# Host-side program construction and the kernel entry point rearranged

A Trainium2 kernel in raw Bass, reviewed for correctness before it was run.

## The reference

~~~python
import math
import jax, jax.numpy as jnp
from jax import lax
import numpy as np
D_MODEL = 1024
BATCH = 1
SEQ = 512
DEPTH = 2
CHUNK = 64
N_MIXERS = 2
N_A = (DEPTH + 1) // 2
N_B = DEPTH // 2
D_RNN = D_MODEL
RG_BLOCKS = 4
RG_BW = D_RNN // RG_BLOCKS
CONV_W = 4
RG_C = 8.0
SB_HEADS = 16
SB_HEAD_DIM = D_MODEL // SB_HEADS
Q_BLOCK = 128
D_FF = int(math.ceil(8 * D_MODEL / 3 / 256) * 256)
RMS_EPS = 1e-6
def _rmsnorm(x, g):
    x32 = x.astype(jnp.float32)
    y = x32 * lax.rsqrt(jnp.mean(x32 * x32, axis=-1, keepdims=True) + RMS_EPS)
    return (y * g.astype(jnp.float32)).astype(x.dtype)
def _causal_depthwise_conv(x, w, b):
    c = x.shape[-1]
    y = lax.conv_general_dilated(
        x, w.astype(x.dtype)[:, None, :], window_strides=(1,),
        padding=[(CONV_W - 1, 0)], dimension_numbers=("NWC", "WIO", "NWC"),
        feature_group_count=c)
    return y + b.astype(x.dtype)
def _linear_scan(a, u):
    def combine(l, r):
        a_l, b_l = l
        a_r, b_r = r
        return a_l * a_r, a_r * b_l + b_r
    _, h = lax.associative_scan(combine, (a, u), axis=1)
    return h
def _rglru_mixer(h, w_in, conv_w, conv_b, w_r, b_r, w_i, b_i, lam, w_out):
    bsz, s, _ = h.shape
    proj = h @ w_in.astype(h.dtype)
    gate_br, x_br = proj[..., :D_RNN], proj[..., D_RNN:]
    gate = jax.nn.gelu(gate_br, approximate=True)
    xc = _causal_depthwise_conv(x_br, conv_w, conv_b)
    xg = xc.reshape(bsz, s, RG_BLOCKS, RG_BW).astype(jnp.float32)
    r = jax.nn.sigmoid(jnp.einsum("bsnc,ncd->bsnd", xg, w_r.astype(jnp.float32)).reshape(bsz, s, D_RNN)
                       + b_r.astype(jnp.float32))
    i = jax.nn.sigmoid(jnp.einsum("bsnc,ncd->bsnd", xg, w_i.astype(jnp.float32)).reshape(bsz, s, D_RNN)
                       + b_i.astype(jnp.float32))
    log_a = RG_C * r * jax.nn.log_sigmoid(lam.astype(jnp.float32))
    a = jnp.exp(log_a)
    mult = jnp.sqrt(jnp.maximum(-jnp.expm1(2.0 * log_a), 0.0))
    u = mult * (i * xc.astype(jnp.float32))
    hs = _linear_scan(a, u)
    y = (hs * gate.astype(jnp.float32)).astype(h.dtype)
    return y @ w_out.astype(h.dtype)
def _stick_breaking_attention(q, k, v):
    bsz, nh, s, dh = q.shape
    nq = s // Q_BLOCK
    scale = 1.0 / math.sqrt(dh)
    k32 = k.astype(jnp.float32)
    v32 = v.astype(jnp.float32)
    key_pos = jnp.arange(s)
    q_blocks = q.reshape(bsz, nh, nq, Q_BLOCK, dh).transpose(2, 0, 1, 3, 4)
    starts = jnp.arange(nq) * Q_BLOCK
    def block(args):
        qb, start = args
        z = jnp.einsum("bhqd,bhkd->bhqk", qb.astype(jnp.float32), k32) * scale
        q_pos = start + jnp.arange(Q_BLOCK)
        mask = key_pos[None, :] < q_pos[:, None]
        log_beta = jax.nn.log_sigmoid(z)
        log_1m = jnp.where(mask, jax.nn.log_sigmoid(-z), 0.0)
        suffix = lax.cumsum(log_1m, axis=3, reverse=True) - log_1m
        wts = jnp.where(mask, jnp.exp(log_beta + suffix), 0.0)
        return jnp.einsum("bhqk,bhkd->bhqd", wts, v32)
    out = lax.map(block, (q_blocks, starts))
    return out.transpose(1, 2, 0, 3, 4).reshape(bsz, nh, s, dh).astype(q.dtype)
def _sb_mixer(h, w_qkv, w_out):
    bsz, s, _ = h.shape
    qkv = (h @ w_qkv.astype(h.dtype)).reshape(bsz, s, 3, SB_HEADS, SB_HEAD_DIM)
    qkv = qkv.transpose(2, 0, 3, 1, 4)
    o = _stick_breaking_attention(qkv[0], qkv[1], qkv[2])
    o = o.transpose(0, 2, 1, 3).reshape(bsz, s, D_MODEL)
    return o @ w_out.astype(h.dtype)
def _swiglu(h, w_gate, w_up, w_down):
    g = h @ w_gate.astype(h.dtype)
    u = h @ w_up.astype(h.dtype)
    return (jax.nn.silu(g) * u) @ w_down.astype(h.dtype)
def first_inputs(seed: int = 0) -> dict:
    key = jax.random.key(seed)
    ks = jax.random.split(key, 20)
    f32 = jnp.float32
    def nrm(k, shape, fan_in):
        return jax.random.normal(k, shape, f32) * (fan_in ** -0.5)
    a0 = jax.random.uniform(ks[10], (N_A, D_RNN), f32, 0.9, 0.999)
    base = a0 ** (1.0 / RG_C)
    lam = jnp.log(base) - jnp.log1p(-base)
    return {
        "x": jax.random.normal(ks[0], (BATCH, SEQ, D_MODEL), f32),
        "norm_mix_g": 1.0 + 0.02 * jax.random.normal(ks[1], (DEPTH, D_MODEL), f32),
        "norm_ffn_g": 1.0 + 0.02 * jax.random.normal(ks[2], (DEPTH, D_MODEL), f32),
        "a_w_in": nrm(ks[3], (N_A, D_MODEL, 2 * D_RNN), D_MODEL),
        "a_conv_w": nrm(ks[4], (N_A, CONV_W, D_RNN), CONV_W),
        "a_conv_b": 0.01 * jax.random.normal(ks[5], (N_A, D_RNN), f32),
        "a_w_r": nrm(ks[6], (N_A, RG_BLOCKS, RG_BW, RG_BW), RG_BW),
        "a_b_r": 0.01 * jax.random.normal(ks[7], (N_A, D_RNN), f32),
        "a_w_i": nrm(ks[8], (N_A, RG_BLOCKS, RG_BW, RG_BW), RG_BW),
        "a_b_i": 0.01 * jax.random.normal(ks[9], (N_A, D_RNN), f32),
        "a_lambda": lam,
        "a_w_out": nrm(ks[11], (N_A, D_RNN, D_MODEL), D_RNN),
        "b_w_qkv": nrm(ks[12], (N_B, D_MODEL, 3 * D_MODEL), D_MODEL),
        "b_w_out": nrm(ks[13], (N_B, D_MODEL, D_MODEL), D_MODEL),
        "ffn_w_gate": nrm(ks[14], (DEPTH, D_MODEL, D_FF), D_MODEL),
        "ffn_w_up": nrm(ks[15], (DEPTH, D_MODEL, D_FF), D_MODEL),
        "ffn_w_down": nrm(ks[16], (DEPTH, D_FF, D_MODEL), D_FF),
        "final_g": 1.0 + 0.02 * jax.random.normal(ks[17], (D_MODEL,), f32),
    }
def first_block(x, norm_mix_g, norm_ffn_g, a_w_in, a_conv_w, a_conv_b, a_w_r, a_b_r,
              a_w_i, a_b_i, a_lambda, a_w_out, b_w_qkv, b_w_out,
              ffn_w_gate, ffn_w_up, ffn_w_down, final_g):
    for layer in range(DEPTH):
        h = _rmsnorm(x, norm_mix_g[layer])
        if layer % N_MIXERS == 0:
            j = layer // N_MIXERS
            mix = _rglru_mixer(h, a_w_in[j], a_conv_w[j], a_conv_b[j], a_w_r[j], a_b_r[j],
                               a_w_i[j], a_b_i[j], a_lambda[j], a_w_out[j])
        else:
            j = layer // N_MIXERS
            mix = _sb_mixer(h, b_w_qkv[j], b_w_out[j])
        x = x + mix
        h = _rmsnorm(x, norm_ffn_g[layer])
        x = x + _swiglu(h, ffn_w_gate[layer], ffn_w_up[layer], ffn_w_down[layer])
    return _rmsnorm(x, final_g)
DEPTH_2 = 1
GRID_W = 64
HEAD_DIM = 64
NA_HEADS = 8
NA_KH_MAX = 8
NA_KW = 16
NA_QBLK = 16
NA_BAND = 2 * NA_KW
NA_W = NA_HEADS * HEAD_DIM
GQA_HEADS = 8
GQA_KV_HEADS = 2
GQA_QBLK = 128
ROPE_THETA = 10000.0
GQA_Q_W = GQA_HEADS * HEAD_DIM
GQA_KV_W = GQA_KV_HEADS * HEAD_DIM
MEM_TOKENS = 256
MEM_HEADS = 4
MEM_HEAD_DIM = 128
MEM_W = MEM_HEADS * MEM_HEAD_DIM
N_BRANCH = 3
BRANCH_WIDTH = 512
GATE_W = N_BRANCH * D_MODEL
IN_W = 3 * NA_W + GQA_Q_W + 2 * GQA_KV_W + MEM_W + GATE_W
N_EXPERTS = 16
EC_CAPACITY_FACTOR = 2
D_FF_EXPERT = 1024
LN_EPS = 1e-5
DN_ALPHA = (2 * DEPTH_2) ** 0.25
DN_BETA = (8 * DEPTH_2) ** -0.25
NEG_INF = -1e30
def _split_points():
    sizes = (NA_W, NA_W, NA_W, GQA_Q_W, GQA_KV_W, GQA_KV_W, MEM_W)
    return tuple(int(v) for v in np.cumsum(sizes))
def layer_norm(x, g, b):
    xf = x.astype(jnp.float32)
    mu = jnp.mean(xf, axis=-1, keepdims=True)
    var = jnp.mean(jnp.square(xf - mu), axis=-1, keepdims=True)
    return ((xf - mu) * lax.rsqrt(var + LN_EPS) * g.astype(jnp.float32) + b.astype(jnp.float32)).astype(x.dtype)
def rms_norm(x, g):
    xf = x.astype(jnp.float32)
    ms = jnp.mean(jnp.square(xf), axis=-1, keepdims=True)
    return (xf * lax.rsqrt(ms + RMS_EPS) * g.astype(jnp.float32)).astype(x.dtype)
def axial_rope_tables(seq_len):
    t = jnp.arange(seq_len)
    row = (t // GRID_W).astype(jnp.float32)
    col = (t % GRID_W).astype(jnp.float32)
    half = HEAD_DIM // 2
    inv = ROPE_THETA ** (-jnp.arange(0, half, 2, dtype=jnp.float32) / half)
    ang = jnp.concatenate([row[:, None] * inv, col[:, None] * inv], axis=-1)
    return jnp.cos(ang), jnp.sin(ang)
def apply_rope(x, cos, sin):
    xf = x.astype(jnp.float32)
    x1, x2 = xf[..., 0::2], xf[..., 1::2]
    c, s = cos[None, :, None, :], sin[None, :, None, :]
    out = jnp.stack([x1 * c - x2 * s, x1 * s + x2 * c], axis=-1).reshape(x.shape)
    return out.astype(x.dtype)
def neighbourhood_attention(q, k, v, rpb):
    S, H, dh = q.shape
    rows = S // GRID_W
    kh = min(NA_KH_MAX, rows)
    ncb = GRID_W // NA_QBLK
    qg = q.reshape(rows, ncb, NA_QBLK, H, dh)
    kg = k.reshape(rows, GRID_W, H, dh)
    vg = v.reshape(rows, GRID_W, H, dh)
    r = jnp.arange(rows)
    row_start = jnp.clip(r - kh // 2, 0, rows - kh)
    key_rows = row_start[:, None] + jnp.arange(kh)
    cb = jnp.arange(ncb)
    band_start = jnp.clip(cb * NA_QBLK - NA_KW // 2, 0, GRID_W - NA_BAND)
    key_cols = band_start[:, None] + jnp.arange(NA_BAND)
    ri = key_rows[:, None, :, None]
    ci = key_cols[None, :, None, :]
    k_blk = kg[ri, ci]
    v_blk = vg[ri, ci]
    qcol = cb[:, None] * NA_QBLK + jnp.arange(NA_QBLK)
    col_start = jnp.clip(qcol - NA_KW // 2, 0, GRID_W - NA_KW)
    kc = key_cols[:, None, :]
    in_win = (kc >= col_start[:, :, None]) & (kc < col_start[:, :, None] + NA_KW)
    dr = key_rows - r[:, None]
    dc = jnp.clip(kc - qcol[:, :, None] + NA_KW - 1, 0, 2 * NA_KW - 2)
    bias = rpb[:, (dr + NA_KH_MAX - 1)[:, None, None, :, None], dc[None, :, :, None, :]]
    scores = jnp.einsum('rcqhd,rckwhd->hrcqkw', qg, k_blk,
                        preferred_element_type=jnp.float32) * (1.0 / math.sqrt(dh))
    scores = jnp.where(in_win[None, None, :, :, None, :], scores + bias.astype(jnp.float32), NEG_INF)
    p = jax.nn.softmax(scores, axis=(-2, -1))
    out = jnp.einsum('hrcqkw,rckwhd->rcqhd', p.astype(v.dtype), v_blk)
    return out.reshape(S, H * dh)
def gqa_attention(q, k, v, q_gain, k_gain, cos, sin):
    q = apply_rope(rms_norm(q, q_gain), cos, sin)
    k = apply_rope(rms_norm(k, k_gain), cos, sin)
    B, S, Hq, dh = q.shape
    hkv = k.shape[2]
    grp = Hq // hkv
    nblk = S // GQA_QBLK
    qb = q.reshape(B, nblk, GQA_QBLK, hkv, grp, dh).transpose(1, 0, 3, 4, 2, 5)
    scale = 1.0 / math.sqrt(dh)
    def block(qi):
        s = jnp.einsum('bkgqd,bskd->bkgqs', qi, k, preferred_element_type=jnp.float32) * scale
        p = jax.nn.softmax(s, axis=-1)
        return jnp.einsum('bkgqs,bskd->bqkgd', p.astype(v.dtype), v)
    out = lax.map(block, qb)
    return out.transpose(1, 0, 2, 3, 4, 5).reshape(B, S, Hq * dh)
def memory_attention(q, mk, mv):
    B, S, H, dm = q.shape
    s = jnp.einsum('bshd,bmhd->bhsm', q, mk, preferred_element_type=jnp.float32) * (1.0 / math.sqrt(dm))
    p = jax.nn.softmax(s, axis=-1)
    return jnp.einsum('bhsm,bmhd->bshd', p.astype(mv.dtype), mv).reshape(B, S, H * dm)
def expert_choice_ffn(x, w_router, w_gate_up, w_down):
    B, T, D = x.shape
    cap = EC_CAPACITY_FACTOR * T // N_EXPERTS
    logits = jnp.einsum('btd,de->bte', x, w_router, preferred_element_type=jnp.float32)
    aff = jax.nn.softmax(logits, axis=-1)
    gate, idx = lax.top_k(jnp.swapaxes(aff, 1, 2), cap)
    bidx = jnp.arange(B)[:, None, None]
    xs = x[bidx, idx]
    h = jnp.einsum('becd,edf->becf', xs, w_gate_up)
    hg, hu = jnp.split(h, 2, axis=-1)
    ye = jnp.einsum('becf,efd->becd', jax.nn.silu(hg) * hu, w_down)
    ye = ye * gate[..., None].astype(ye.dtype)
    return jnp.zeros_like(x).at[bidx, idx].add(ye)
def second_inputs(seed: int = 0) -> dict:
    key = jax.random.key(seed)
    ks = jax.random.split(key, 20)
    def nrm(k, shape, scale):
        return jax.random.normal(k, shape, jnp.float32) * scale
    return {
        "x": nrm(ks[0], (BATCH, SEQ, D_MODEL), 1.0),
        "mem": nrm(ks[1], (BATCH, MEM_TOKENS, D_MODEL), 1.0),
        "w_in": nrm(ks[2], (DEPTH_2, D_MODEL, IN_W), D_MODEL ** -0.5),
        "b_gate": nrm(ks[3], (DEPTH_2, GATE_W), 0.1),
        "na_rpb": nrm(ks[4], (DEPTH_2, NA_HEADS, 2 * NA_KH_MAX - 1, 2 * NA_KW - 1), 0.05),
        "gqa_q_gain": 1.0 + nrm(ks[5], (DEPTH_2, HEAD_DIM), 0.1),
        "gqa_k_gain": 1.0 + nrm(ks[6], (DEPTH_2, HEAD_DIM), 0.1),
        "w_mem_kv": nrm(ks[7], (DEPTH_2, D_MODEL, 2 * MEM_W), D_MODEL ** -0.5),
        "w_branch": nrm(ks[8], (DEPTH_2, N_BRANCH, BRANCH_WIDTH, D_MODEL), BRANCH_WIDTH ** -0.5),
        "w_out": nrm(ks[9], (DEPTH_2, D_MODEL, D_MODEL), D_MODEL ** -0.5 * DN_BETA),
        "ln1_g": 1.0 + nrm(ks[10], (DEPTH_2, D_MODEL), 0.1),
        "ln1_b": nrm(ks[11], (DEPTH_2, D_MODEL), 0.02),
        "w_router": nrm(ks[12], (DEPTH_2, D_MODEL, N_EXPERTS), D_MODEL ** -0.5),
        "w_gate_up": nrm(ks[13], (DEPTH_2, N_EXPERTS, D_MODEL, 2 * D_FF_EXPERT), D_MODEL ** -0.5),
        "w_down": nrm(ks[14], (DEPTH_2, N_EXPERTS, D_FF_EXPERT, D_MODEL), D_FF_EXPERT ** -0.5 * DN_BETA),
        "ln2_g": 1.0 + nrm(ks[15], (DEPTH_2, D_MODEL), 0.1),
        "ln2_b": nrm(ks[16], (DEPTH_2, D_MODEL), 0.02),
    }
def second_block(x, mem, w_in, b_gate, na_rpb, gqa_q_gain, gqa_k_gain, w_mem_kv, w_branch, w_out,
              ln1_g, ln1_b, w_router, w_gate_up, w_down, ln2_g, ln2_b):
    B, S, D = x.shape
    M = mem.shape[1]
    cos, sin = axial_rope_tables(S)
    for l in range(DEPTH_2):
        z = jnp.einsum('bsd,df->bsf', x, w_in[l])
        q_na, k_na, v_na, q_g, k_g, v_g, q_m, gate_logits = jnp.split(z, _split_points(), axis=-1)
        rpb = na_rpb[l]
        y_na = lax.map(lambda qkv: neighbourhood_attention(qkv[0], qkv[1], qkv[2], rpb),
                       (q_na.reshape(B, S, NA_HEADS, HEAD_DIM),
                        k_na.reshape(B, S, NA_HEADS, HEAD_DIM),
                        v_na.reshape(B, S, NA_HEADS, HEAD_DIM)))
        y_gqa = gqa_attention(q_g.reshape(B, S, GQA_HEADS, HEAD_DIM),
                              k_g.reshape(B, S, GQA_KV_HEADS, HEAD_DIM),
                              v_g.reshape(B, S, GQA_KV_HEADS, HEAD_DIM),
                              gqa_q_gain[l], gqa_k_gain[l], cos, sin)
        mkv = jnp.einsum('bmd,df->bmf', mem, w_mem_kv[l])
        mk, mv = jnp.split(mkv, 2, axis=-1)
        y_mem = memory_attention(q_m.reshape(B, S, MEM_HEADS, MEM_HEAD_DIM),
                                 mk.reshape(B, M, MEM_HEADS, MEM_HEAD_DIM),
                                 mv.reshape(B, M, MEM_HEADS, MEM_HEAD_DIM))
        branches = jnp.stack([y_na, y_gqa, y_mem], axis=2)
        proj = jnp.einsum('bsgk,gkd->bsgd', branches, w_branch[l])
        gates = jax.nn.sigmoid(gate_logits + b_gate[l]).reshape(B, S, N_BRANCH, D)
        merged = jnp.sum(gates * proj, axis=2)
        mix = jnp.einsum('bsd,de->bse', merged, w_out[l])
        x = layer_norm(DN_ALPHA * x + mix, ln1_g[l], ln1_b[l])
        ffn = expert_choice_ffn(x, w_router[l], w_gate_up[l], w_down[l])
        x = layer_norm(DN_ALPHA * x + ffn, ln2_g[l], ln2_b[l])
    return x
def setup_inputs(seed=0):
    out = dict(first_inputs(seed))
    for name, value in second_inputs(seed + 1).items():
        if name != "x":
            out[name + "_2"] = value
    return out
def reference(
    x, norm_mix_g, norm_ffn_g, a_w_in, a_conv_w, a_conv_b, a_w_r, a_b_r, a_w_i, a_b_i, a_lambda,
    a_w_out, b_w_qkv, b_w_out, ffn_w_gate, ffn_w_up, ffn_w_down, final_g, mem_2, w_in_2,
    b_gate_2, na_rpb_2, gqa_q_gain_2, gqa_k_gain_2, w_mem_kv_2, w_branch_2, w_out_2, ln1_g_2,
    ln1_b_2, w_router_2, w_gate_up_2, w_down_2, ln2_g_2, ln2_b_2,
):
    x = first_block(
        x, norm_mix_g, norm_ffn_g, a_w_in, a_conv_w, a_conv_b, a_w_r, a_b_r, a_w_i, a_b_i,
        a_lambda, a_w_out, b_w_qkv, b_w_out, ffn_w_gate, ffn_w_up, ffn_w_down, final_g,
    )
    return second_block(
        x, mem_2, w_in_2, b_gate_2, na_rpb_2, gqa_q_gain_2, gqa_k_gain_2, w_mem_kv_2,
        w_branch_2, w_out_2, ln1_g_2, ln1_b_2, w_router_2, w_gate_up_2, w_down_2, ln2_g_2,
        ln2_b_2,
    )
_drawn_inputs = setup_inputs
def setup_inputs(seed=0):
    import zlib
    import numpy as np
    out = dict(_drawn_inputs(seed))
    spreads = {}
    factors = {'norm_mix_g': 2.92,
     'a_b_r': 8.0,
     'a_b_i': 8.0,
     'b_gate_2': 8.0,
     'na_rpb_2': 29.273,
     'gqa_q_gain_2': 8.0,
     'gqa_k_gain_2': 8.0,
     'ln2_b_2': 2.75}
    for name, (base, spread) in spreads.items():
        noise = np.random.default_rng([zlib.crc32(name.encode()), seed]).standard_normal(out[name].shape)
        drawn = base * np.exp(spread * noise) if base else spread * noise
        out[name] = __import__('jax').numpy.asarray(drawn.astype(out[name].dtype))
    for name, factor in factors.items():
        out[name] = (out[name] * factor).astype(out[name].dtype)
    return out
~~~

## The kernel before

This version passed the check below.

Parts that the change does not touch are left out, as marked.

~~~python
import math
from contextlib import ExitStack
import numpy as np
import concourse.bass as bass
from concourse import mybir
F = mybir.dt.float32
R = mybir.dt.float32r
B16 = mybir.dt.bfloat16
ALU = mybir.AluOpType
ACT = mybir.ActivationFunctionType
AX = mybir.AxisListType
T = 512
D = 1024
DC = 8
FF = 2816
FH = 11
ALPHA = 2.0 ** 0.25
RMS_EPS = 1e-6
LN_EPS = 1e-5
NRAW = 7
NSPL = 3
AHEAD = 2
NE = 16
CAP = 64
NSLOT = 12
VEC = {}
# ... lines 27 to 32 left out
NVEC = _at
CST = {}
# ... lines 35 to 39 left out
NCST = _at
# ... lines 41 to 91 left out
def program(nc, I, OUT, plan, stop=None):
    ctx = ExitStack()
    rec = []
    with ctx:
        def sb(name, shape, dt=F, cx=None):
            return (cx or ctx).enter_context(nc.sbuf_tensor(name, shape, dt))
        def sem(name):
            return ctx.enter_context(nc.semaphore(name))
        Q = Queues({e: sem("s_" + e) for e in ("pe", "act", "dve", "pool")})
        PS = ctx.enter_context(nc.psum_tensor("PS", [128, 8, 512], F))
        X = sb("X", [128, DC, T])
        V = sb("V", [128, NVEC])
        C = sb("C", [128, NCST])
        RS = sb("RS", [128, T])
        ST = sb("ST", [128, T])
        SQ = sb("SQ", [128, 2, T])
        SA = sb("SA", [128, T])
        LC = sb("LC", [128, 16])
        WRT = sb("WRT", [128, DC, NE])
        AF = sb("AF", [128, 4 * NE])
        PO = sb("PO", [128, 4 * NE])
        SM = sb("SM", [128, 16])
        dense = ExitStack()
        HH = sb("HH", [128, DC, T], R, dense)
        HL = sb("HL", [128, DC, T], R, dense)
        RAW = [sb(f"RAW{i}", [128, 1024], F, dense) for i in range(NRAW)]
        WH = [sb(f"WH{i}", [128, 1024], R, dense) for i in range(NSPL)]
        WL = [sb(f"WL{i}", [128, 1024], R, dense) for i in range(NSPL)]
# ... lines 120 to 148 left out
        def load_unit(i):
            name, idx, nt = plan[i]
            j, buf, w = raws.claim()
            src = I[name][idx].rearrange("p a b -> p (a b)")
            raw_at[i] = (j, buf, Q.dma("sp", buf[:, 0:nt * 128], src, d_raw[j], *w))
        def split_unit(i):
            nt = plan[i][2]
            n = nt * 128
            rj, buf, t_raw = raw_at.pop(i)
# ... lines 158 to 161 left out
            raws.release(rj, t_lo)
            if i + NRAW < len(plan):
                load_unit(i + NRAW)
            ready[i] = (j, wh, wl, t_hi, t_lo)
        def use(name, idx, nt):
            i = count[0]
            count[0] += 1
            rec.append((name, idx, nt))
            if plan is None:
                return (0, WH[0], WL[0], None, None)
            assert plan[i] == (name, idx, nt)
            if i == 0:
                for k in range(min(NRAW, len(plan))):
                    load_unit(k)
                for k in range(AHEAD):
                    split_unit(k)
            if i + AHEAD < len(plan):
                split_unit(i + AHEAD)
            return ready.pop(i)
        def mm3(out, wh, wl, xh, xl, start, stop, waits):
            Q.wait("pe", *waits)
            Q.raw("pe", lambda e: e.matmul(out, wh, xh, start=start, stop=False))
            Q.raw("pe", lambda e: e.matmul(out, wh, xl, start=False, stop=False))
            return Q.do("pe", lambda e: e.matmul(out, wl, xh, start=False, stop=stop))
        def lin(units, rhs, n=T):
            b, bank, w = banks.claim()
# ... lines 188 to 236 left out
        GX = sb("GX", [128, 2, T], F, dense)
# ... lines 238 to 280 left out
        YH = sb("YH", [128, DC, T], R, ph)
        YL = sb("YL", [128, DC, T], R, ph)
        XB = [sb(f"XB{i}", [128, T + 4], F, ph) for i in range(2)]
        XC = [sb(f"XC{i}", [128, T], F, ph) for i in range(4)]
        XCH = [sb(f"XCH{i}", [128, T], R, ph) for i in range(2)]
        XCL = [sb(f"XCL{i}", [128, T], R, ph) for i in range(2)]
        GG = [sb(f"GG{i}", [128, T], F, ph) for i in range(2)]
        RI = [sb(f"RI{i}", [128, 2, T], F, ph) for i in range(2)]
        TA = [sb(f"TA{i}", [128, 3, T], F, ph) for i in range(2)]
# ... lines 290 to 376 left out
        def ffn(l, g, gi):
            ph = ExitStack()
            start = Q.now()
            MH = sb(f"MH{l}", [128, FH, T], R, ph)
            ML = sb(f"ML{l}", [128, FH, T], R, ph)
# ... lines 382 to 419 left out
        def sb_mixer():
            ph = ExitStack()
            start = Q.now()
            YH = sb("OH", [128, DC, T], R, ph)
            YL = sb("OL", [128, DC, T], R, ph)
            QK = [sb(f"QK{i}", [128, 3, T], F, ph) for i in range(2)]
            VN = [sb(f"VN{i}", [128, T], F, ph) for i in range(2)]
            AL = sb("AL", [128, 1280], F, ph)
            PP = sb("PP", [128, 1280], F, ph)
            PH = sb("PH", [128, 1280], R, ph)
            PL = sb("PL", [128, 1280], R, ph)
            W = sb("W", [128, 1280], F, ph)
            TR = sb("TR", [128, 256], R, ph)
            IB = sb("IB", [128, 256], B16, ph)
# ... lines 434 to 444 left out
            def scores(h):
# ... lines 446 to 448 left out
                for j in (0, 1, 3, 2):
                    o, n = off[j], wid[j]
                    Q.wait("pe", w, tc, qk_t[z])
                    Q.raw("pe", lambda e, o=o, n=n, j=j: e.matmul(
                        S[:, o:o + n], QK[z][p:p + 64, 1, 128 * j:128 * j + 128], QK[z][p:p + 64, 0, 128 * j:512],
                        start=(j != 3), stop=False, skip_group_check=True))
                    ml = Q.do("pe", lambda e, o=o: e.matmul(S[:, o:o + 128], IB[:, 0:128], IB[:, 128:256],
                                                           start=False, stop=False, skip_group_check=True))
                return gj, S, ml
            def softplus(S, ml):
# ... lines 459 to 470 left out
            def weights(gj, S, tp):
# ... lines 472 to 474 left out
                for i, (j, jj, P) in enumerate(todo):
                    lhs = TR[:, 0:128] if jj == j else TR[:, 128:256]
                    o = off[j] + 128 * (jj - j)
                    f = lambda e, o=o, jj=jj, P=P, lhs=lhs: e.matmul(
                        S[:, o:o + wid[jj]], lhs, P[:, off[jj]:off[jj] + wid[jj]], start=False,
                        stop=(jj == 3 and P is PL), skip_group_check=True)
                    if i < len(todo) - 1:
# ... lines 482 to 583 left out
        def mixer2():
# ... lines 585 to 592 left out
            MKV = sb("MKV", [128, 4, 2, 256], F, pm)
            pk = ExitStack()
            MF = sb("MF", [128, 2, 256], F, pk)
            MMH = sb("MMH", [128, DC, 256], R, pk)
            MML = sb("MML", [128, DC, 256], R, pk)
# ... lines 598 to 603 left out
            VT = sb("VT", [128, 2, 256], F, pk)
# ... lines 605 to 621 left out
            QM = sb("QM", [128, 2, T], F, pm)
            PM = [sb(f"PM{i}", [128, 256], F, pm) for i in range(2)]
            PT = [sb(f"PT{i}", [128, 2, T], F, pm) for i in range(2)]
# ... lines 625 to 666 left out
            KG = sb("KG", [128, T], F, pg)
            VG = sb("VG", [128, T], F, pg)
            ZG = [sb(f"ZG{i}", [128, T], F, pg) for i in range(2)]
            PG = [sb(f"PG{i}", [128, T], F, pg) for i in range(2)]
# ... lines 671 to 738 left out
            NQ = [sb(f"NQ{i}", [128, 2, T], F, pn) for i in range(2)]
            NB = sb("NB", [128, 4, 256], F, pn)
            NV = [sb(f"NV{i}", [128, 1024], F, pn) for i in range(2)]
            BI = [sb(f"BI{i}", [128, 2, 384], F, pn) for i in range(2)]
            SN = [sb(f"SN{i}", [128, 256], F, pn) for i in range(2)]
            PN = [sb(f"PN{i}", [128, 256], F, pn) for i in range(2)]
            NT = [sb(f"NT{i}", [128, 2, 128], F, pn) for i in range(2)]
# ... lines 746 to 748 left out
            def na_pair(c):
# ... lines 750 to 781 left out
                def score(u):
# ... lines 783 to 788 left out
                    b, bank, w = banks.claim()
                    Q.raw("pe", lambda e: e.matmul(bank[:, 0:256], q, k, start=True, stop=False), w, st["t"])
                    tok = Q.do("pe", lambda e: e.matmul(bank[:, 0:256], anti, bi, start=False, stop=True), st["b"])
                    m = SM[:, 4 * (u % 2):4 * (u % 2) + 1]
                    mask = cst("mask", 256 * (0, 1, 1, 2)[cb], 256)
# ... lines 794 to 828 left out
            GH = sb("GH", [128, DC, T], R, ph)
            GL = sb("GL", [128, DC, T], R, ph)
# ... lines 831 to 833 left out
            for d in range(DC):
                acc = SQ[:, d % 2, :]
                for g in range(3):
                    G = GX[:, n % 2, :]
# ... lines 838 to 904 left out
        def experts():
            start = Q.now()
            px = ExitStack()
            SL = [sb(f"SL{i}", [128, 2048], F, px) for i in range(8)]
            GT = sb("GT", [128, 8, T], F, px)
            XS = sb("XS", [128, DC, NE * CAP], F, px)
            pr = ExitStack()
            XNH = sb("XNH", [128, 4, D], R, pr)
            XNL = sb("XNL", [128, 4, D], R, pr)
# ... lines 914 to 943 left out
            LT = sb("LT", [16, T], F, pa)
            WK = sb("WK", [16, T], F, pa)
# ... lines 946 to 948 left out
            ON = sb("ON", [16, T], F, pa)
# ... lines 950 to 1008 left out
            PE = sb("PE", [128, 4, NE * CAP], R, pr)
            GG = sb("GGX", [128, NE * CAP], F, pr)
# ... lines 1011 to 1043 left out
                            tok = Q.do("pe", f) if (tc == 3 and P is XNL) else Q.raw("pe", f)
                    t = Q.do("act" if d % 2 else "dve", (lambda e, bank=bank, d=d, half=half: e.activation(
                        XS[:, d, 512 * half:512 * half + 512], bank, ACT.Copy)) if d % 2 else
                        (lambda e, bank=bank, d=d, half=half: e.tensor_copy(XS[:, d, 512 * half:512 * half + 512], bank)),
                        tok, start2)
                    banks.release(b, t)
                    xs_t[half].append(t)
            pr.close()
            start3 = Q.now()
            for c in range(DC):
                t = Q.do("dve", lambda e, c=c: e.tensor_scalar(X[:, c, :], X[:, c, :], ALPHA, None, ALU.mult), xt[c], xr[c],
                         start3)
                xt[c], xr[c] = [t], []
            SG = sb("SG", [128, D], F, px)
            HP = sb("HP", [128, D], F, px)
            HT = sb("HT", [128, DC, 128], F, px)
            YS = sb("YS", [128, D], F, px)
            for i in range(8, NSLOT):
                SL.append(sb(f"SL{i}", [128, 2048], F, px))
                load(i, start3)
            sg_r, hp_r, ht_r, ys_r = (list(start3) for _ in range(4))
            at = [0]
            def take():
                i = at[0]
                at[0] += 1
                return i, slots[i][0], slots[i][1]
            def drop(i, tok):
                if i + NSLOT < len(loads):
                    load(i + NSLOT, tok)
            for i in range(8):
                hb = [banks.claim() for _ in range(4)]
                Q.wait("pe", *[h[2] for h in hb], *xs_t[i // 4])
                for k in range(8):
                    two = [take(), take()]
                    Q.wait("pe", two[0][2], two[1][2])
                    for n in range(4):
                        for e2 in range(2):
                            s = two[e2][1]
                            tok = Q.do("pe", lambda e, n=n, e2=e2, s=s, k=k, i=i, bank=hb[n][1]: e.matmul(
                                bank[64 * e2:64 * e2 + 64, :], XS[:, k, (2 * i + e2) * 64:(2 * i + e2) * 64 + 64],
                                s[:, 512 * n:512 * n + 512], start=(k == 0), stop=(k == 7)))
                    drop(two[0][0], tok)
                    drop(two[1][0], tok)
                ht_t = []
                for n in range(2):
                    t = Q.do("act", lambda e, n=n, bank=hb[n][1]: e.activation(SG[:, 512 * n:512 * n + 512], bank, ACT.Silu), tok, sg_r)
                    banks.release(hb[n][0], t)
                    t = Q.do("dve", lambda e, n=n, bank=hb[2 + n][1]: e.tensor_tensor(
                        HP[:, 512 * n:512 * n + 512], SG[:, 512 * n:512 * n + 512], bank, ALU.mult), t, tok, hp_r)
                    banks.release(hb[2 + n][0], t)
                    ht_t.append(t)
                sg_r = [t]
                tts = []
                for half in range(2):
                    tt, tv = turned(HT[:, 4 * half:4 * half + 4, :], HP[:, 512 * half:512 * half + 512], 4,
                                    ht_t[half], ht_r)
                    tts.append(tv)
                hp_r = [tt]
                yb = [banks.claim() for _ in range(2)]
                Q.wait("pe", *[y[2] for y in yb], tts)
                for k in range(4):
                    two = [take(), take()]
                    Q.wait("pe", two[0][2], two[1][2])
                    for a in range(2):
                        for n in range(2):
                            for e2 in range(2):
                                s = two[e2][1]
                                tok = Q.do("pe", lambda e, n=n, e2=e2, s=s, k=k, a=a, bank=yb[n][1]: e.matmul(
                                    bank[64 * e2:64 * e2 + 64, :], HT[:, 2 * k + a, 64 * e2:64 * e2 + 64],
                                    s[:, 1024 * a + 512 * n:1024 * a + 512 * n + 512], start=(k == 0 and a == 0),
                                    stop=(k == 3 and a == 1)))
                    drop(two[0][0], tok)
                    drop(two[1][0], tok)
                ht_r = [tok]
                ty = []
                for n in range(2):
                    t = Q.do("act", lambda e, n=n, bank=yb[n][1]: e.activation(YS[:, 512 * n:512 * n + 512], bank, ACT.Copy), tok, ys_r)
                    banks.release(yb[n][0], t)
                    ty.append(t)
                for d in range(DC):
                    b, bank, w = banks.claim()
                    tok = Q.do("pe", lambda e, d=d, bank=bank, i=i: e.matmul(bank, YS[:, 128 * d:128 * d + 128], GT[:, i, :],
                                                                            start=True, stop=True), w, ty, gt_t)
                    add_x(d, b, bank, tok)
                    if i == 7:
                        mean_part(d)
                ys_r = [tok]
            px.close()
        if stop is None:
            experts()
            outs = []
            def store(c):
                outs.append(Q.dma("sp", OUT[c], X[:, c, :], d_out, xt[c]))
            layer_norm("l2g", "l2b", done=store)
            Q.wait("sp", outs[-1])
        engines = (("sync", "sp"), ("gpsimd", "pool"), ("scalar", "act"), ("vector", "dve"), ("tensor", "pe"))
        with nc.Block() as block:
            def body(key):
                def run(e):
                    for f in Q.q[key]:
                        f(e)
                return run
            block.sync(body("sp"))
            block.gpsimd(body("pool"))
            block.scalar(body("act"))
            block.vector(body("dve"))
            block.tensor(body("pe"))
    return rec
def _consts():
    c = np.zeros((128, NCST), np.float32)
    i = np.arange(128)
    def put(n, a):
        c[:, CST[n]:CST[n] + a.shape[1]] = a
    put("ident", np.eye(128, dtype=np.float32))
    put("ones", np.ones((128, 128), np.float32))
    put("bones", (i[:, None] // 64 == i[None, :] // 64).astype(np.float32))
    put("anti", np.eye(128, dtype=np.float32)[::-1])
    put("tri", (i[:, None] >= i[None, :]).astype(np.float32))
    put("nmask", np.where(i[:, None] < i[None, :], 0.0, -1e30).astype(np.float32))
    sw = np.zeros((128, 128), np.float32)
    sw[i[1::2], i[0::2]] = -1.0
    sw[i[0::2], i[1::2]] = 1.0
    put("swap", sw)
    t = np.arange(T)
    half = 32
    inv = (np.float32(10000.0) ** (-np.arange(0, half, 2, dtype=np.float32) / np.float32(half))).astype(np.float32)
    ang = np.concatenate([(t // 64).astype(np.float32)[:, None] * inv, (t % 64).astype(np.float32)[:, None] * inv], 1)
    ang = ang[:, (i % 64) // 2].T
    put("cos", np.cos(ang).astype(np.float32))
    put("sin", np.sin(ang).astype(np.float32))
    for n, cb in enumerate((0, 1, 3)):
        bs = min(max(cb * 16 - 8, 0), 32)
        col = cb * 16 + i % 16
        st = np.clip(col - 8, 0, 48)
        kc = bs + np.arange(256) % 32
        m = (kc[None, :] >= st[:, None]) & (kc[None, :] < st[:, None] + 16)
        c[:, CST["mask"] + 256 * n:CST["mask"] + 256 * n + 256] = np.where(m, 0.0, -1e30)
    put("iota", np.tile(np.arange(1, 65, dtype=np.float32), (128, 1)))
    return c
def _tiles(w):
    k, n = w.shape
    return np.ascontiguousarray(w.reshape(k // 128, 128, n // 128, 128).transpose(2, 1, 0, 3))
def _layout(a):
    f = {k: np.asarray(v) for k, v in a.items()}
    col = lambda v: np.ascontiguousarray(v.reshape(-1, 128).T)
    vec = np.zeros((128, NVEC), np.float32)
    def put(n, v):
        vec[:, VEC[n]:VEC[n] + v.shape[1]] = v
    put("gmix", col(f["norm_mix_g"]))
    put("gffn", col(f["norm_ffn_g"]))
    put("gfin", col(f["final_g"]))
    put("cw", col(f["a_conv_w"]))
    put("cb", col(f["a_conv_b"]))
    put("br", col(f["a_b_r"]))
    put("bi", col(f["a_b_i"]))
    put("lam", col(f["a_lambda"]))
    put("bg", col(f["b_gate_2"]))
    put("qg", np.concatenate([f["gqa_q_gain_2"]] * 2, 1).T)
    put("kg", np.concatenate([f["gqa_k_gain_2"]] * 2, 1).T)
    put("l1g", col(f["ln1_g_2"]))
    put("l1b", col(f["ln1_b_2"]))
    put("l2g", col(f["ln2_g_2"]))
    put("l2b", col(f["ln2_b_2"]))
    vec[:, VEC["eps"]] = RMS_EPS
    vec[:, VEC["eps"] + 1] = LN_EPS
    rows = lambda m: np.ascontiguousarray(m.T.reshape(-1, 128, m.shape[0]).transpose(1, 0, 2))
    heads = np.array([0, 4, 1, 5, 2, 6, 3, 7])
    order = (heads[:, None] * 64 + np.arange(64)).ravel()
    w2 = f["w_in_2"][0]
    w2 = np.concatenate([w2[:, :1536], w2[:, 1536 + order], w2[:, 2048:]], 1)
    wb = f["w_branch_2"][0].copy()
    wb[1] = wb[1][order]
    wr, wi = f["a_w_r"][0], f["a_w_i"][0]
    wri = np.stack([np.stack([_tiles(w[n]) for w in (wr, wi)]) for n in range(4)])
    wri = np.ascontiguousarray(wri.transpose(0, 3, 1, 2, 4, 5).reshape(4, 128, 8, 128))
    wd = f["ffn_w_down"]
    rpb = np.zeros(16 + 8 * 465 + 32, np.float32)
    rpb[16:16 + 3720] = f["na_rpb_2"].reshape(-1)
    return {
        "x": rows(f["x"][0]),
        "mem": rows(f["mem_2"][0]),
        "vec": vec,
        "cst": _consts(),
        "win": _tiles(f["a_w_in"][0]),
        "wri": wri,
        "wout": _tiles(f["a_w_out"][0]),
        "wg": np.stack([_tiles(w) for w in f["ffn_w_gate"]]),
        "wu": np.stack([_tiles(w) for w in f["ffn_w_up"]]),
        "wd": np.stack([np.stack([_tiles(w[:1408]), _tiles(w[1408:])]) for w in wd]),
        "wqkv": _tiles(f["b_w_qkv"][0]),
        "wbo": _tiles(f["b_w_out"][0]),
        "w2": _tiles(w2),
        "wmkv": _tiles(f["w_mem_kv_2"][0]),
        "wbr": np.stack([_tiles(w) for w in wb]),
        "w2o": _tiles(f["w_out_2"][0]),
        "rpb": rpb,
        "wrt": np.ascontiguousarray(f["w_router_2"][0].reshape(8, 128, 16).transpose(1, 0, 2)),
        "wgu": np.ascontiguousarray(f["w_gate_up_2"][0]),
        "wdn": np.ascontiguousarray(f["w_down_2"][0]),
    }
def _program(arrays, plan, stop=None):
    from concourse import bacc
    nc = bacc.Bacc("TRN2", target_bir_lowering=False, num_devices=1)
    aps = {n: nc.dram_tensor(f"in_{n}_dram", a.shape, mybir.dt.from_np(a.dtype), kind="ExternalInput").ap()
           for n, a in arrays.items()}
    out = nc.dram_tensor("out_dram", (DC, 128, T), F, kind="ExternalOutput").ap()
    return nc, program(nc, aps, out, plan, stop)
def kernel(**inputs):
    from concourse.bass_utils import run_bass_kernel_spmd
    arrays = _layout(inputs)
    _, plan = _program(arrays, None)
    nc, _ = _program(arrays, plan)
    r = run_bass_kernel_spmd(nc, [{f"in_{n}_dram": a for n, a in arrays.items()}], core_ids=[0])
    got = r.results[0]["out_dram"]
    return np.ascontiguousarray(got.reshape(D, T).T)[None]
~~~

## The change

The change separates creating the core object from filling it. `_build(nc, arrays, plan, stop)` declares the DRAM inputs and output on an object it is given and returns the recorded weight plan. `kernel` creates one object for a planning pass with `plan=None`, then a second one that is built with the recorded plan and run. The engine program itself is meant to stay exactly as it was.

~~~diff
--- before.py
+++ after.py
@@ -1240,19 +1240,19 @@
         "wrt": np.ascontiguousarray(f["w_router_2"][0].reshape(8, 128, 16).transpose(1, 0, 2)),
         "wgu": np.ascontiguousarray(f["w_gate_up_2"][0]),
         "wdn": np.ascontiguousarray(f["w_down_2"][0]),
     }
-def _program(arrays, plan, stop=None):
-    from concourse import bacc
-    nc = bacc.Bacc("TRN2", target_bir_lowering=False, num_devices=1)
+def _build(nc, arrays, plan, stop=None):
     aps = {n: nc.dram_tensor(f"in_{n}_dram", a.shape, mybir.dt.from_np(a.dtype), kind="ExternalInput").ap()
            for n, a in arrays.items()}
     out = nc.dram_tensor("out_dram", (DC, 128, T), F, kind="ExternalOutput").ap()
-    return nc, program(nc, aps, out, plan, stop)
+    return program(nc, aps, out, plan, stop)
 def kernel(**inputs):
-    from concourse.bass_utils import run_bass_kernel_spmd
+    import concourse.bacc as _bacc
+    from concourse.bass_utils import run_bass_kernel_spmd as _run
     arrays = _layout(inputs)
-    _, plan = _program(arrays, None)
-    nc, _ = _program(arrays, plan)
-    r = run_bass_kernel_spmd(nc, [{f"in_{n}_dram": a for n, a in arrays.items()}], core_ids=[0])
+    plan = _build(_bacc.Bacc("TRN2", target_bir_lowering=False, num_devices=1), arrays, None)
+    nc = _bacc.Bacc("TRN2", target_bir_lowering=False, num_devices=1)
+    _build(nc, arrays, plan)
+    r = _run(nc, [{f"in_{n}_dram": a for n, a in arrays.items()}], core_ids=[0])
     got = r.results[0]["out_dram"]
     return np.ascontiguousarray(got.reshape(D, T).T)[None]
~~~

## The check

The check is the build for the chip, then a run in the instruction-level simulator with its race detector on. The run must end, and the outputs must be finite and agree with the reference within bounds. The ways it can end:

A. it passes
B. a data race: two accesses to the same memory (SBUF, PSUM or DRAM) that nothing orders, a PSUM bank conflict among them
C. a semaphore race: a wait that different increments can meet, or an increment or clear that is not ordered with a wait and can change what the wait sees
D. deadlock or hang: instructions wait on each other for ever, whether the build finds the cycle, the simulator stops, or the run times out
E. NaN or inf turns up in an output or on the way
F. wrong values: finite, but they differ from the reference by more than the check allows
G. a read of memory that was never written or still holds another tile's data, or an access out of bounds
H. the build refuses the kernel: no space, an operand or instruction that the hardware rules do not allow, or a check of the builder such as low-precision accumulation
I. the chip stops the program with an error

## The review, before the run

**What the diff reaches.** Only `_program`, now `_build`, and `kernel` change. `program`, `_consts`, `_tiles` and `_layout` have no edited lines. The first question is therefore whether `program` is called with the same arguments in the same order. The second is whether the object that is run is the one built with the plan.

**Which object runs.** Before, `nc, _ = _program(arrays, plan)` returned the second object. Now `nc = _bacc.Bacc("TRN2", target_bir_lowering=False, num_devices=1)` creates it, `_build(nc, arrays, plan)` fills it in place, and `_run(nc, ...)` receives it. The danger would be reusing the planning object. That would ask one object to declare the same DRAM tensor names a second time. The planning pass uses a separate temporary, so this does not happen.

**The plan.** `_build` ends in `return program(nc, aps, out, plan, stop)`, and `program` ends in `return rec`. `plan = _build(..., arrays, None)` therefore binds the list itself and no longer a pair. No leftover tuple unpacking remains. The second pass checks each use with `assert plan[i] == (name, idx, nt)`, so a wrong object would fail at once. Discarding the second pass's return value is harmless.

**Names and scope.** `import concourse.bacc as _bacc` yields the same module as `from concourse import bacc`. `_build` needs `mybir`, `F`, `DC` and `T`, all defined at module level. `_run` aliases `run_bass_kernel_spmd`. No visible caller still uses `_program`. The left-out lines end well before the wrapper, and the diff marks them as untouched.

**Tensors and layouts.** Input names stay `in_{n}_dram`, shapes and dtypes still come from `arrays`, and dictionary order is preserved. The output is still `"out_dram", (DC, 128, T)`. The run's input map uses the same names, and the result is still read by `reshape(D, T).T`, so 8 × 128 = 1024 rows become columns as before.

**Object lifetime.** The first object used to stay bound to `_` until the second build finished. It can now be freed before that build. A cache keyed by object identity could in principle confuse the two. In the code shown, `Queues` and the on-chip tensors are created inside `program` per call and the DRAM tensors inside `_build`, so no kernel-side state crosses. This is the place that deserves the least trust, and the doubt is small.

**Synchronisation.** No wait, increment or buffer count moves. The expert loop still takes 8 × (16 + 8) = 192 slots through `NSLOT = 12`, with `drop` passing the last matmul token of each group to the next load. The final `Q.wait("sp", outs[-1])` is unchanged. Any race or deadlock would have to be present in the version that passed.

**PSUM.** The paired expert matmuls write partitions 0–63 and 64–127 of one bank, each half with its own start. The Trainium skill's PSUM page says clearing covers a bank by written quadrants, so the two halves do not clear each other. In `scores`, the widths 512, 384, 256 and 128 sum to 1280. The order `(0, 1, 3, 2)` with `start=(j != 3)` fits block 3 sharing block 1's bank. The `off` table is left out, but it is not changed either.

**Space and operand rules.** Allocation sequence and sizes are identical, so the build's space and legality checks see the same program.

**Numerics.** Constants, weights and instruction order are the same, so finite values and error bounds carry over from the passing version.

Chances: A 96%, B 0.5%, C 0.5%, D 0.5%, E 0.2%, F 0.8%, G 0.3%, H 1%, I 0.2%.

Forecast: A

## The result

The version passed the check.

## Why

It holds because the diff moves only host Python. `program`, `_consts`, `_tiles` and `_layout` have no edited line, and `program` gets the same five arguments: `return program(nc, aps, out, plan, stop)`. The version before passed, and nothing shown gives the builder a different instruction stream. Four places in the wrapper could have broken that.

**Which object is run.** `nc = _bacc.Bacc(...)` makes the second object, `_build(nc, arrays, plan)` fills it, and `_run(nc, ...)` runs it. The planning object is a temporary inside the `plan = ...` line. Had that object been kept and run, its program would be the planning one. There `use` returns `(0, WH[0], WL[0], None, None)`, and `load_unit` and `split_unit` are never called from `use`. Its matmuls would read weight tiles that `use` never had loaded. Not run.

**What `plan` is bound to.** `_program` returned a pair, while `_build` returns only what `program` returns, which is `rec`. The caller changed in step, from `_, plan = ...` to `plan = _build(...)`. Had the old return of a pair been kept beside the new assignment, `plan[0]` would be the core object, and `assert plan[i] == (name, idx, nt)` would stop the build at the first `use`. Had the second call passed `None`, the early return in `use` would have skipped that assert and left the weights unloaded. Neither was run.

**One build per object.** Each `_build` declares every `in_{n}_dram` and `out_dram` on the object it is given. One shared object would be asked to declare the same names a second time. There are two `_bacc.Bacc(...)` calls, one per build.

**Names between build and run.** The tensors are declared as `f"in_{n}_dram"`, the run's map is keyed by the same expression, and the result is read from `"out_dram"`. The output is still `(DC, 128, T)`, which `got.reshape(D, T).T` turns into 512 rows of 1024.

Inside the kernel the orderings are those of the version before. The expert loop takes 8 × 2 slots for the first product and 4 × 2 for the second, 24 a trip and 192 over eight trips. `drop` still passes the matmul token to the load that takes the slot again. The paired expert matmuls write 64 partitions each, which are different quadrants. By the Trainium skill's PSUM page, a start clears the written-bits of the bank only on the quadrants written, so the second half's start does not touch the first half's sum.

The evidence does not settle why every left-out line is sound, nor how near the output comes to the bounds. That rests on the earlier pass and on this one. It also does not show that the two builds emit identical instructions. That follows from the unchanged source, and no listing is shown.

## On a chip

A simulator pass leaves open how float32 and float32r products round on silicon, and whether timing on a chip exposes an ordering that the race detector did not model; nothing shown settles either. The output stores share the semaphore `d_out`, and the Trainium skill's DMA page warns that increments of several transfers in flight mix. The final wait is therefore safe only if it asks for the full total, which depends on helper lines that are left out.

## The review in hindsight

The review was right. The deciding step was to settle that only the wrapper changes, and then to follow two things a wrapper can confuse: which object reaches `_run`, and whether `plan` is the list or a pair. Both were closed by lines of code.

It noted that the plan assert would catch a wrong object. It did not say that a second call with `None` would pass that guard, because `use` returns before the assert. That call is the slip the assert would not stop, and `_build(nc, arrays, plan)` rules it out.

The doubt it ranked first, a cache keyed by the identity of a freed object, has no line of the code shown behind it. It was given little weight.

## What to carry to other kernels

When a change touches only the host wrapper, check that the kernel builder receives the same arguments, that the object handed to the run is the one built with the recorded plan, and that every caller follows a changed return value. In a build that first records a plan and then uses it, look for the path that accepts a missing plan in silence. Guards placed after that early return do not catch a real build that was handed no plan.
